# A change to a kernel

A Trainium2 kernel in Tile. Each change is traced through the code before it is run; then its result is given, and at the end why.

## The inputs

From the reference program:

~~~python
D_MODEL = 1024
BATCH = 1
SEQ = 512
DEPTH = 1
D_MIX = 2 * D_MODEL
D_POOL = D_MIX // 2
D_MLSTM = D_MIX - D_POOL
POOL_WINDOWS = (2, 4, 8, 16)
N_POOL_GROUPS = len(POOL_WINDOWS)
POOL_GROUP_DIM = D_POOL // N_POOL_GROUPS
N_HEADS = 4
HEAD_DIM = D_MLSTM // N_HEADS
QKV_BLOCK = 4
N_QKV_BLOCKS = D_MLSTM // QKV_BLOCK
CONV_WIDTH = 5
CHUNK = 128
N_DIRS = 2
EPS = 1e-6
NEG_INF = -1e30
DEPTH_2 = 2
N_MIXERS = 2
HEAD_DIM_2 = 64
ROPE_THETA = 10000.0
NORM_EPS = 1e-6
NSA_HEADS = 16
NSA_KV_HEADS = 4
CMP_LEN = 32
CMP_STRIDE = 16
CMP_HIDDEN = 256
SLC_LEN = 64
SLC_TOPK = 16
WIN_LEN = 512
FORCE_BONUS = 1e4
SLC_Q_CHUNK = 16
NSA_IN_DIM = NSA_HEADS * HEAD_DIM_2 + 6 * NSA_KV_HEADS * HEAD_DIM_2 + 3 * NSA_HEADS
SWA_HEADS = 16
SWA_KV_HEADS = 2
SWA_WINDOW = 128
SWA_IN_DIM = SWA_HEADS * HEAD_DIM_2 + 2 * SWA_KV_HEADS * HEAD_DIM_2
Q_BLOCK = 128
D_FF = 2816
CONV_WIDTH_2 = 3
N_A = (DEPTH_2 + 1) // 2
N_B = DEPTH_2 // 2
_drawn_inputs = setup_inputs
def setup_inputs(seed=0):
    out = dict(first_inputs(seed))
    for name, value in second_inputs(seed + 1).items():
        if name != "x":
            out[name + "_2"] = value
    return out
def setup_inputs(seed=0):
    import zlib
    import numpy as np
    out = dict(_drawn_inputs(seed))
    spreads = {}
    factors = {'conv_b': 3.187,
     'nsa_cmp_pe_2': 6.799,
     'nsa_gate_b_2': 3.787,
     'swa_b_qkv_2': 2.982,
     'swa_sinks_2': 59.28,
     'swa_b_o_2': 23.921,
     'ffn_conv_b_2': 3.977,
     'norm_mix_2': 6.056,
     'norm_ffn_2': 2.712,
     'norm_final_2': 7.768}
    for name, (base, spread) in spreads.items():
        noise = np.random.default_rng([zlib.crc32(name.encode()), seed]).standard_normal(out[name].shape)
        drawn = base * np.exp(spread * noise) if base else spread * noise
        out[name] = __import__('jax').numpy.asarray(drawn.astype(out[name].dtype))
    for name, factor in factors.items():
        out[name] = (out[name] * factor).astype(out[name].dtype)
    return out
~~~

## The kernel

This version passes the check below. Parts that the changes do not touch are left out, as marked.

~~~python
from contextlib import ExitStack
import numpy as np
import concourse.bacc as bacc
import concourse.bass as bass
import concourse.tile as tile
from concourse import mybir
from concourse.bass_utils import run_bass_kernel_spmd
from concourse.masks import make_identity
F32 = mybir.dt.float32
F32R = mybir.dt.float32r
BF16 = mybir.dt.bfloat16
I32 = mybir.dt.int32
AF = mybir.ActivationFunctionType
OP = mybir.AluOpType
AX = mybir.AxisListType.X
PSUM = bass.MemoryType.PSUM
D = 1024
T = 512
NT = 4
KC = 8
DFF = 2816
NF = DFF // 128
SEGS = ((0, 8), (8, 8), (16, 6))
EPS = 1e-6
NEG = -1e30
POOL_WINDOWS = (2, 4, 8, 16)
class Model:
    def __init__(self, ctx, tc, a, out, stop=None):
        self.ctx, self.tc, self.nc, self.a, self.out = ctx, tc, tc.nc, a, out
        nc = tc.nc
        self.uid = 0
        self.rot_ps = 0
        self.wpool = False
        con = self.con = ctx.enter_context(tc.tile_pool(name="con", bufs=1))
        self.per = ctx.enter_context(tc.tile_pool(name="per", bufs=1))
        self.wp = ctx.enter_context(tc.tile_pool(name="wp", bufs=1))
        self.ps = ctx.enter_context(tc.tile_pool(name="ps", bufs=1, space=PSUM))
        self.H = self.per.tile([128, KC, T], F32, name="H")
        self.first_loads()
        self.ident = con.tile([128, 128], F32, name="ident")
        make_identity(nc, self.ident)
        self.identb = con.tile([128, 128], BF16, name="identb")
        make_identity(nc, self.identb)
        self.ones = con.tile([128, 1], F32, name="ones")
        nc.gpsimd.memset(self.ones, 1.0)
    def first_loads(self):
        nc, a = self.nc, self.a
        vec = self.con.tile([128, a["vecs"].shape[1]], F32, name="vec")
        nc.scalar.dma_start(vec, a["vecs"])
        nc.sync.dma_start(self.H[:, 0:1, :], a["xT"][:, 0:1, :])
        self.first = self.unit(a["w_in"], 0)
        for k0, k1 in ((1, 2), (2, 4), (4, 6), (6, 8)):
            nc.sync.dma_start(self.H[:, k0:k1, :], a["xT"][:, k0:k1, :])
        self.vec, self.voff = vec, VOFF
    def v(self, name, i=0, n=1):
        o = self.voff[name][0] + i
        return self.vec[:, o:o + n]
    def n(self, s):
        self.uid += 1
        return f"{s}{self.uid}"
    def psum(self, tag, bufs, shape=(128, 512)):
        return self.ps.tile(list(shape), F32, name=self.n(tag), tag=tag, bufs=bufs)
    def mm_ps(self, shape=(128, 512)):
        return self.psum("mm", 2, shape)
    def tp_ps(self, shape=(128, 512)):
        return self.psum("tp", 2, shape)
    def s_ps(self, shape=(128, 512)):
        return self.psum("S", 3, shape)
    def o_ps(self, shape=(128, 512)):
        return self.psum("po", 1, shape)
    def wide_ps(self, shape=(128, 512)):
        self.rot_ps = (self.rot_ps + 1) % 6
        return (self.mm_ps, self.s_ps, self.s_ps, self.mm_ps, self.s_ps, self.o_ps)[self.rot_ps](shape)
    def raw(self, dram, i, cols=1024):
        r = self.wp.tile([128, 1024], F32, name=self.n("wr"), tag="wr", bufs=3)
        self.nc.sync.dma_start(r[:, :cols], dram[i])
        return r
    def unit(self, dram, i, cols=1024):
        nc = self.nc
        r = self.raw(dram, i, cols)
        h = self.wp.tile([128, 1024], F32R, name=self.n("wh"), tag="wh", bufs=3)
        l = self.wp.tile([128, 1024], F32R, name=self.n("wl"), tag="wl", bufs=3)
        nc.scalar.copy(h[:, :cols], r[:, :cols])
        (nc.gpsimd if self.wpool else nc.vector).tensor_tensor(l[:, :cols], r[:, :cols], h[:, :cols], op=OP.subtract)
        return h, l
    def mm3(self, ps, wh, wl, xh, xl, first, last):
        mm = self.nc.tensor.matmul
        mm(ps, wh, xh, start=first, stop=False)
        mm(ps, wh, xl, start=False, stop=False)
        mm(ps, wl, xh, start=False, stop=last)
    def linear(self, dram, i, xh, xl, nk=KC, m=128, wide=False, pre=None, n=T):
        wh, wl = pre or self.unit(dram, i, nk * m)
        ps = self.wide_ps() if wide else self.mm_ps()
        for k in range(nk):
            c = slice(k * m, (k + 1) * m)
            self.mm3(ps[:m, :n], wh[:, c], wl[:, c], xh[k], xl[k], k == 0, k == nk - 1)
        return ps
    def split(self, src, pool, tag, bufs, shape=(128, 512), scale=None):
        nc = self.nc
        h = pool.tile(list(shape), F32R, name=self.n(tag + "h"), tag=tag + "h", bufs=bufs)
        l = pool.tile(list(shape), F32R, name=self.n(tag + "l"), tag=tag + "l", bufs=bufs)
        self.split_into(h, l, src, scale)
        return h, l
    def split_into(self, h, l, src, scale=None):
        nc = self.nc
        if scale is None:
            nc.scalar.copy(h, src)
            nc.vector.tensor_tensor(l, src, h, op=OP.subtract)
        else:
            nc.scalar.activation(h, src, AF.Copy, scale=scale)
            nc.vector.scalar_tensor_tensor(l, src, scale, h, op0=OP.mult, op1=OP.subtract)
    def newton(self, var, n):
        nc, V = self.nc, self.nc.vector
        t = lambda s, d=F32: self.con.tile([128, n], d, name=self.n(s), tag=s, bufs=2)
        yi, y, hv, q = t("nwi", I32), t("nwy"), t("nwh"), t("nwq")
        V.tensor_single_scalar(yi, var.bitcast(I32), 1, op=OP.logical_shift_right)
        V.tensor_scalar(y.bitcast(I32), yi, -1, 0x5F3759DF, op0=OP.mult, op1=OP.add)
        V.tensor_scalar(hv, var, -0.5, None, op0=OP.mult)
        for it in range(3):
            V.tensor_tensor(q, y, y, op=OP.mult)
            V.tensor_tensor(q, q, hv, op=OP.mult)
            V.scalar_tensor_tensor(y, q, 1.5, y, op0=OP.add, op1=OP.mult)
        return y
    def colsum(self, acc):
        ps = self.tp_ps([128, NT])
        for j in range(NT):
            self.nc.tensor.matmul(ps[:, j:j + 1], acc[:, j * 128:(j + 1) * 128], self.ones,
                                  start=True, stop=True)
        return ps
    def bcast(self, col, out):
        ps = self.tp_ps()
        for j in range(NT):
            self.nc.tensor.matmul(ps[:, j * 128:(j + 1) * 128],
                                  col[:, j:j + 1].to_broadcast([128, 128]), self.ident,
                                  start=True, stop=True)
        self.nc.scalar.copy(out, ps)
    def rstd(self, acc):
        ps = self.colsum(acc)
        var = self.con.tile([128, NT], F32, name=self.n("var"), tag="var", bufs=2)
        self.nc.vector.tensor_scalar(var, ps, 1.0 / D, EPS, op0=OP.mult, op1=OP.add)
        return self.newton(var, NT)
    def xin(self, k, gain):
        nc = self.nc
        h = self.per.tile([128, T], F32R, name=self.n("xh"), tag="xh", bufs=KC)
        l = self.per.tile([128, T], F32R, name=self.n("xl"), tag="xl", bufs=KC)
        self.split_into(h, l, self.H[:, k, :], gain)
        return h, l
    def accsq(self, k, acc, scale=None):
        nc = self.nc
        dst = self.per.tile([128, T], F32, name=self.n("sq"), tag="sq", bufs=3)
        acc = dst if k == 0 else acc
        if scale is None:
            nc.scalar.activation(dst, self.H[:, k, :], AF.Square)
        else:
            nc.scalar.activation(dst, self.H[:, k, :], AF.Square, scale=scale)
        if k:
            e = nc.vector if k == KC - 1 else nc.gpsimd
            e.tensor_tensor(acc, acc, dst, op=OP.add)
        return acc
    def norm_x(self, gname):
        xs = [self.xin(k, self.v(gname, k)) for k in range(KC)]
        return [x[0] for x in xs], [x[1] for x in xs]
    def norm_r(self):
        acc = None
        for k in range(KC):
            acc = self.accsq(k, acc)
        y = self.rstd(acc)
        rb = self.per.tile([128, T], F32, name=self.n("rb"), tag="rb", bufs=1)
        self.bcast(y, rb)
        return rb
    def first_block(self):
        tc, nc, a = self.tc, self.nc, self.a
        V, G, S, PE = nc.vector, nc.gpsimd, nc.scalar, nc.tensor
        with ExitStack() as ctx:
            lp = ctx.enter_context(tc.tile_pool(name="l0", bufs=1))
            mxp = lp.tile([128, KC, T + 4], F32, name="mxp")
            cc = lp.tile([128, KC, T], F32, name="cc")
# ... lines 178 to 180 left out
            gp_ = l0g.enter_context(tc.tile_pool(name="l0g", bufs=1))
# ... lines 182 to 185 left out
            weff = gp_.tile([128, 16, 100], F32, name="weff")
            G.memset(weff, 0.0)
            for m in range(KC):
                ps = pre[m] if m < 2 else self.linear(a["w_in"], m, xh, xl, wide=True)
                V.tensor_tensor(mxp[:, m, 2:T + 2], ps, rb, op=OP.mult)
                acc = gp_.tile([128, T], F32, name=self.n("cv"), tag="cv", bufs=2)
# ... lines 192 to 206 left out
            with tc.tile_pool(name="l0a", bufs=1) as pp:
                self.pool_mixer(pp, xh, xl, rb)
            with tc.tile_pool(name="l0b", bufs=1) as hp:
                self.mlstm(hp, mxp, cc, xh, xl, rb)
    def fold_gates(self, gp_, weff):
        nc, a = self.nc, self.a
        V = nc.vector
        wg = gp_.tile([128, 24, 4, 16], F32, name="wg")
        co = gp_.tile([128, 24, 4], F32, name="co")
# ... lines 216 to 225 left out
    def gates(self, lp, pp, gps):
        nc = self.nc
        V, G, S, PE = nc.vector, nc.gpsimd, nc.scalar, nc.tensor
        t = lambda s: pp.tile([36, T], F32, name=s)
# ... lines 230 to 233 left out
        S.activation(ex, ex, AF.Exp, scale=-1.0)
        S.activation(ex, ex, AF.Ln, bias=1.0)
# ... lines 236 to 246 left out
        nmh = lp.tile([36, T], F32R, name="nmh")
        nml = lp.tile([36, T], F32R, name="nml")
        S.activation(nmh, M, AF.Copy, scale=-1.0)
        V.scalar_tensor_tensor(nml, M, -1.0, nmh, op0=OP.mult, op1=OP.subtract)
        identr = lp.tile([36, 36], F32R, name="identr")
# ... lines 252 to 257 left out
        gcol = lp.tile([128, NT, 36], F32, name="gcol")
        ecol = lp.tile([128, NT, 36], F32, name="ecol")
# ... lines 260 to 262 left out
    def pool_mixer(self, pp, xh, xl, rb):
        nc, a = self.nc, self.a
        V, G, S, PE = nc.vector, nc.gpsimd, nc.scalar, nc.tensor
        W = T + 16
        pinv = pp.tile([128, 4, 16], F32, name="pinv")
# ... lines 268 to 271 left out
        for g, w in enumerate(POOL_WINDOWS):
# ... lines 273 to 275 left out
            for i in range(2):
                ps = self.linear(a["w_in"], 8 + 4 * g + i, xh, xl, wide=True)
                up = pp.tile([128, W], F32, name=self.n("up"), tag="up", bufs=2)
# ... lines 279 to 282 left out
                for st in range(g + 1):
                    n = pp.tile([128, W], F32, name=self.n("sw"), tag="sw", bufs=3)
# ... lines 285 to 299 left out
            for i in range(2):
                m = 2 * g + i
                ps = self.linear(a["w_in"], 8 + 4 * g + 2 + i, xh, xl, wide=True)
                z = pp.tile([128, T], F32, name=self.n("pz"), tag="pz", bufs=3)
# ... lines 304 to 316 left out
    def mlstm(self, hp, mxp, cc, xh, xl, rb):
        nc, a = self.nc, self.a
        V, G, S, PE = nc.vector, nc.gpsimd, nc.scalar, nc.tensor
        gcol, ecol, nmh, nml, identr = self.gate_tiles
        ST = {}
        def qk(hd):
# ... lines 323 to 340 left out
            vh = hp.tile([128, NT, 258], F32R, name=self.n("vh"), tag="vh", bufs=2)
            vl = hp.tile([128, NT, 258], F32R, name=self.n("vl"), tag="vl", bufs=2)
# ... lines 343 to 353 left out
            mb = hp.tile([128, 2, T], F32, name=self.n("mb"), tag="mb", bufs=1)
# ... lines 355 to 362 left out
        def scores(hd):
            qh, ql, kh, kl, vh, vl, mb = ST[hd]
            P = {}
            for i in range(NT):
# ... lines 367 to 370 left out
                for d in range(2):
                    t0, t1 = (128 * i, T) if d == 0 else (0, 128 * (i + 1))
                    w = t1 - t0
                    e = hp.tile([128, T], F32, name=self.n("e"), tag="e", bufs=4)
# ... lines 375 to 381 left out
                    ph = hp.tile([128, w], F32R, name=self.n("ph"), tag=f"ph{d}{i}", bufs=1)
                    pl = hp.tile([128, w], F32R, name=self.n("pl"), tag=f"pl{d}{i}", bufs=1)
# ... lines 384 to 386 left out
        def values(hd, P):
            qh, ql, kh, kl, vh, vl, mb = ST[hd]
            mv = hp.tile([128, NT, 2], F32, name=self.n("mv"), tag="mv", bufs=2)
            hs = hp.tile([128, NT, 256], F32, name=self.n("hs"), tag="hs", bufs=1)
            for j in range(NT):
                num = []
                rd = hp.tile([128, 2], F32, name=self.n("rd"), tag="rd", bufs=2)
# ... lines 394 to 408 left out
                st = hp.tile([128, 6], F32, name=self.n("st"), tag="st", bufs=2)
# ... lines 410 to 412 left out
        def tail(hd, hs, mv):
            var = hp.tile([128, NT], F32, name=self.n("lv"), tag="lv", bufs=2)
# ... lines 415 to 426 left out
        def mz(m):
            ps = self.linear(a["w_in"], 24 + m, xh, xl)
            V.tensor_tensor(mxp[:, m, 2:T + 2], ps, rb, op=OP.mult)
        def silu(ms):
            for m in ms:
                z = mxp[:, m, 2:T + 2]
                self.tc.keep_in_program_order(S.activation(z, z, AF.Silu))
        qk(0)
        for hd in range(4):
            P = scores(hd)
# ... lines 437 to 455 left out
    def mm3h(self, ps, lh, ll, rh, rl, first, last):
        mm = self.nc.tensor.matmul
        mm(ps, lh, rh, start=first, stop=False)
        mm(ps, lh, rl, start=False, stop=False)
        mm(ps, ll, rh, start=False, stop=last)
    def mid_norm_x(self):
        V = self.nc.vector
        gg = self.con.tile([128, KC], F32, name="gg")
        V.tensor_tensor(gg, self.v("norm_out_g", 0, KC), self.v("norm_mix0", 0, KC), op=OP.mult)
        xh, xl = [], []
        for k in range(KC):
            h, l = self.xin(k, gg[:, k:k + 1])
            xh.append(h)
            xl.append(l)
        return xh, xl
    def mid_norm_r(self):
        V = self.nc.vector
        a1 = a2 = None
        for k in range(KC):
            a1 = self.accsq(k, a1)
            a2 = self.accsq(k, a2, self.v("norm_out_g", k))
        y1 = self.rstd(a1)
        ps = self.colsum(a2)
        v2 = self.con.tile([128, NT], F32, name="v2")
        V.tensor_tensor(v2, y1, y1, op=OP.mult)
        V.tensor_tensor(v2, v2, ps, op=OP.mult)
        V.tensor_scalar(v2, v2, 1.0 / D, EPS, op0=OP.mult, op1=OP.add)
        y2 = self.newton(v2, NT)
        V.tensor_tensor(y2, y2, y1, op=OP.mult)
        rb = self.per.tile([128, T], F32, name=self.n("rb"), tag="rb", bufs=1)
        self.bcast(y2, rb)
        return rb, y1
    def rot_half(self, pool, src):
        r = self.per.tile([128, T], F32, name=self.n("rot"), tag="sq", bufs=3)
        for b in range(4):
            self.nc.sync.dma_start(r[32 * b:32 * b + 32], src[32 * (b ^ 1):32 * (b ^ 1) + 32])
        return r
    def rope(self, pool, ps, cs, out, bias=None):
        V, G, S = self.nc.vector, self.nc.gpsimd, self.nc.scalar
        x = self.per.tile([128, T], F32, name=self.n("sq"), tag="sq", bufs=3)
        if bias is None:
            S.copy(x, ps)
        else:
            S.activation(x, ps, AF.Identity, bias=bias)
            ps = x
        r = self.rot_half(pool, x)
        G.tensor_tensor(r, r, cs[1], op=OP.mult)
        V.tensor_tensor(out, ps, cs[0], op=OP.mult)
        V.tensor_tensor(out, out, r, op=OP.add)
    def dup_k(self, kh, kl, kf, gp):
        V, S = self.nc.vector, self.nc.scalar
        s = slice(64 * gp, 64 * gp + 64)
        o = slice(64 - 64 * gp, 128 - 64 * gp)
        S.activation(kh[s], kf[s], AF.Copy, scale=0.125)
        V.scalar_tensor_tensor(kl[s], kf[s], 0.125, kh[s], op0=OP.mult, op1=OP.subtract)
        S.copy(kh[o], kh[s])
        S.copy(kl[o], kl[s])
    def stack_q(self, pool, qf, par, bufs):
        V, S = self.nc.vector, self.nc.scalar
        qs = pool.tile([128, T], F32R, name=self.n("qs"), tag="qs", bufs=bufs)
        s = slice(64 * par, 64 * par + 64)
        o = slice(64 - 64 * par, 128 - 64 * par)
        S.copy(qs[s], qf[s])
        V.tensor_tensor(qs[o], qf[s], qs[s], op=OP.subtract)
        return qs
    def stack_pair(self, pool, qf, bufs, lbufs):
        nc = self.nc
        a, b = [pool.tile([128, T], F32R, name=self.n("qs"), tag="qs", bufs=bufs) for _ in range(2)]
        lo = pool.tile([128, T], F32R, name=self.n("ql"), tag="ql", bufs=lbufs)
        self.split_into(a, lo, qf)
        for o, i in ((b[64:128], a[64:128]), (b[0:64], lo[64:128]), (a[64:128], lo[0:64])):
            nc.sync.dma_start(o.bitcast(F32), i.bitcast(F32))
        return [a, b]
    def v_nat(self, pool, vT, tag, bufs):
        nc = self.nc
        ps = self.tp_ps([128, NT, 2, 64])
        for j in range(NT):
            nc.tensor.transpose(ps[:, j], vT[:, j * 128:(j + 1) * 128], self.ident)
        v = pool.tile([128, NT, 2, 128], F32R, name=self.n(tag), tag=tag, bufs=bufs)
        self.split_into(v[:, :, :, 0:64], v[:, :, :, 64:128], ps)
        return v
    def attn_consts(self, pool):
        nc = self.nc
        G = nc.gpsimd
        self.caus = pool.tile([128, 128], BF16, name="caus")
        G.memset(self.caus, 0.0)
        G.affine_select(self.caus, self.caus, pattern=[[-1, 128]], base=0, channel_multiplier=1,
                        compare_op=OP.is_ge, fill=NEG)
    def pt_bank(self, pool, srcs):
        ps = self.tp_ps([128, 2, 2, 128])
        for x in range(2):
            for h in range(2):
                self.nc.tensor.transpose(ps[:, x, h, :], srcs[x][h], self.ident)
        return self.split(ps, pool, "pt", 3, shape=(128, 2, 2, 128))
    def pv(self, o, v, ph, pl, first, last):
        self.nc.tensor.matmul(o, v, ph, start=first, stop=False)
        self.nc.tensor.matmul(o, v, pl, start=False, stop=last)
    def o_evac(self, pool, po, oh, ol, jp, cp=None):
        nc = self.nc
        V, S = nc.vector, nc.scalar
        c = slice(256 * jp, 256 * jp + 256)
        t = pool.tile([128, 2, 128], F32, name=self.n("ot"), tag="ot", bufs=2)
        lo, hi = slice(0, 64), slice(64, 128)
        S.copy(t[lo], po[hi, :, 0, :])
        S.copy(t[hi], po[lo, :, 1, :])
        V.tensor_tensor(t[lo], po[lo, :, 0, :], t[lo], op=OP.add)
        V.tensor_tensor(t[hi], po[hi, :, 1, :], t[hi], op=OP.add)
        t = t.rearrange("p j q -> p (j q)")
        if cp is not None:
            V.tensor_tensor(t, cp[:, c], t, op=OP.add)
        self.split_into(oh[:, c], ol[:, c], t)
    def nsa(self):
        tc, nc, a = self.tc, self.nc, self.a
        V, G, S, PE = nc.vector, nc.gpsimd, nc.scalar, nc.tensor
        with tc.tile_pool(name="nsa", bufs=1) as ap:
            self.attn_consts(ap)
            cos = ap.tile([128, T], F32, name="cos")
            sin = ap.tile([128, T], F32, name="sin")
            bd = ap.tile([128, 4, 64], F32, name="bd")
            vbd = ap.tile([64, 4, 128], F32, name="vbd")
            gn = ap.tile([128, NT, 48], F32, name="gn")
            cmb = ap.tile([128, NT, 32], F32, name="cmb")
            rm = ap.tile([128, NT, 2], F32, name="rm")
            G.memset(bd, 0.0)
            G.memset(vbd, 0.0)
            G.memset(cmb, 0.0)
            G.affine_select(cmb, cmb, pattern=[[128, NT], [-16, 32]], base=-31, channel_multiplier=1,
# ... lines 583 to 589 left out
            X = {}
            pre = [self.linear(a["nsa_w"], i, xh, xl, wide=True) for i in range(2)]
# ... lines 592 to 595 left out
            pe = ap.tile([128, 2, 32], F32, name="pe")
            nc.scalar.dma_start(pe, a["cmp_pe"])
            w2 = ap.tile([128, 2, 2, 128], F32, name="w2", tag="pth", bufs=3)
            nc.scalar.dma_start(w2, a["cmp_w2"])
            K, VV, Q, O = {}, {}, {}, {}
            def kproj(hf, wide=False):
                for b in range(2):
                    ps = self.linear(a["nsa_w"], 4 + 8 * hf + b, xh, xl, wide=wide)
                    kf = ap.tile([128, T], F32, name=self.n("kf"), tag="kf", bufs=2)
                    self.rope(ap, ps, cs, kf)
                    for gp in range(2):
                        if b == 0:
                            K[2 * hf + gp] = [ap.tile([128, 2, T], F32R, name=self.n("kd"), tag=x, bufs=2)
                                              for x in ("kdh", "kdl")]
                        kh, kl = K[2 * hf + gp]
                        self.dup_k(kh[:, b], kl[:, b], kf, gp)
            def vproj(hf, wide=False):
                for b in range(2):
                    ps = self.linear(a["nsa_w"], 6 + 8 * hf + b, xh, xl, wide=wide)
                    vT = ap.tile([128, T], F32, name=self.n("vT"), tag="kf", bufs=2)
                    V.tensor_tensor(vT, ps, rb, op=OP.mult)
                    VV[b, hf] = self.v_nat(ap, vT, f"vn{b}", 1)
            def qproj(p, wide=False):
                g = p // 2
                ps = self.linear(a["nsa_w"], 8 + 8 * (p // 4) + p % 4, xh, xl, wide=wide)
                qf = ap.tile([128, T], F32, name=self.n("qf"), tag="kf", bufs=2)
                self.rope(ap, ps, cs, qf)
                q = [self.stack_q(ap, qf, par, 6) for par in range(2)]
                Q[p] = [q, qf]
            def cprobs(p):
                Q[p][1] = self.cmp_probs(ap, p, Q[p][1], bd, gn, cmb, rm)
            def cvals(p):
                Q[p][1] = self.cmp_vals(ap, p, Q[p][1], vbd)
            def att(fill):
                steps = [(p, j) for p in range(8) for j in range(NT)]
                P = {}
# ... lines 632 to 635 left out
                for n, (p, j) in enumerate(steps):
# ... lines 637 to 640 left out
                    if j == 0:
                        if p < 5:
                            oh = ap.tile([128, T], F32R, name=self.n("oh"), tag="oh", bufs=5)
                            ol = ap.tile([128, T], F32R, name=self.n("ol"), tag="ol", bufs=5)
                        else:
                            oh = self.per.tile([128, T], F32R, name=self.n("oh"), tag="xh", bufs=KC)
                            ol = self.per.tile([128, T], F32R, name=self.n("ol"), tag="xl", bufs=KC)
                        O[p] = (oh, ol)
                    if j % 2 == 0:
                        po = self.o_ps([128, 2, 2, 128])
                    self.nsa_vals(ap, p, j, P.pop(n), VV, po)
                    if j % 2 == 1:
                        self.o_evac(ap, po, oh, ol, j // 2, Q[p][1])
            def wo(hf, ms, wide=False):
                oh, ol = zip(*[O[4 * hf + i] for i in range(4)])
                for m in ms:
                    ps = self.linear_half(a["nsa_wo"], hf, m, oh, ol, wide)
                    V.tensor_tensor(self.H[:, m, :], ps, self.H[:, m, :], op=OP.add)
            def cproj(kv, pre=None):
                blk = [ap.tile([128, 8, 124], F32, name=self.n("blk"), tag="p", bufs=4) for _ in range(2)]
                for m in range(2):
                    ps = pre[m] if pre else self.linear(a["nsa_w"], 2 * kv + m, xh, xl, wide=True)
                    f = ap.tile([128, T], F32, name=self.n("cf"), tag="kf", bufs=2)
                    if kv == 0:
                        self.rope(ap, ps, cs, f)
                    else:
                        V.tensor_tensor(f, ps, rb, op=OP.mult)
                    self.cmp_blocks(blk, f, m, pe[:, kv])
                return blk
            def gate_proj():
                ps = self.linear(a["nsa_g"], 0, xh, xl, m=48, wide=True)
                gt = ap.tile([48, T], F32, name="gt", tag="kf", bufs=2)
                V.tensor_tensor(gt, ps[:48], rb[:48], op=OP.mult)
                V.tensor_scalar(gt, gt, self.v("nsa_gate_b")[:48], None, op0=OP.add)
                gp = self.tp_ps([128, NT, 48])
                for j in range(NT):
                    PE.transpose(gp[:, j, :], gt[:, j * 128:(j + 1) * 128], self.ident[:48, :48])
                S.activation(gn, gp, AF.Exp, scale=-1.0)
                V.tensor_scalar(gn, gn, 1.0, None, op0=OP.add)
                V.reciprocal(gn, gn)
            def settle():
                r1 = ap.tile([128, T], F32, name="r1", tag="kf", bufs=2)
                self.bcast(y1, r1)
                for k in range(KC):
                    V.scalar_tensor_tensor(self.H[:, k, :], self.H[:, k, :], self.v("norm_out_g", k), r1,
                                           op0=OP.mult, op1=OP.mult)
            bk = cproj(0, pre)
            bv = cproj(1)
            kproj(0, True)
            self.compress(ap, 0, bk, w2, bd, vbd)
            self.compress(ap, 1, bv, w2, bd, vbd)
            settle()
            gate_proj()
            vproj(0, True)
            qproj(0, True)
            cprobs(0)
            qproj(1)
            cvals(0)
            L = lambda f, *x: (lambda: f(*x))
# ... lines 700 to 702 left out
            add(0, 2, qproj, 2)
            add(0, 2, cvals, 1)
            add(1, 0, qproj, 3)
            add(1, 1, cprobs, 2)
            add(2, 0, qproj, 4)
            add(2, 1, cvals, 2)
            add(2, 1, cprobs, 3)
            add(2, 3, cvals, 3)
            add(3, 0, kproj, 1)
            add(3, 1, cprobs, 4)
            add(3, 3, qproj, 5)
            add(3, 3, cvals, 4)
            add(3, 3, cprobs, 5)
            add(4, 0, vproj, 1)
            add(4, 0, qproj, 6)
            add(4, 2, cvals, 5)
            add(4, 2, cprobs, 6)
            add(5, 1, qproj, 7)
            add(5, 1, cprobs, 7)
            add(5, 2, wo, 0, range(0, 2))
# ... lines 723 to 728 left out
            wo(1, range(8), True)
    def linear_half(self, dram, hf, m, xh, xl, wide=False):
        if m % 2 == 0:
            self.wo = self.unit(dram, 4 * hf + m // 2)
        ps = self.wide_ps() if wide else self.mm_ps()
        for k in range(4):
            c = slice((m % 2) * 512 + k * 128, (m % 2) * 512 + k * 128 + 128)
            self.mm3(ps, self.wo[0][:, c], self.wo[1][:, c], xh[k], xl[k], k == 0, k == 3)
        return ps
    def cmp_probs(self, ap, p, qf, bd, gn, cmb, rm):
        nc = self.nc
        V, G, S, PE = nc.vector, nc.gpsimd, nc.scalar, nc.tensor
        g = p // 2
        sh = [128, NT, 2, 32]
        pc = ap.tile(sh, F32, name=self.n("pc"), tag="pc", bufs=2)
        cs = self.tp_ps(sh)
        for j in range(NT):
            PE.matmul(cs[:, j], qf[:, j * 128:(j + 1) * 128], bd[:, g, :], start=True, stop=True)
        V.tensor_tensor(pc, cs, cmb[:, :, None, :].to_broadcast(sh), op=OP.add)
        mx = ap.tile([128, NT, 2], F32, name=self.n("cmx"), tag="cmx", bufs=2)
        V.tensor_reduce(mx, pc, axis=AX, op=OP.max)
        G.tensor_tensor(pc, pc, mx[:, :, :, None].to_broadcast(sh), op=OP.subtract)
        S.activation(pc, pc, AF.Exp)
        V.tensor_reduce(mx, pc, axis=AX, op=OP.add)
        V.reciprocal(mx, mx)
        gv = gn.rearrange("p j (h b) -> p j h b", b=3)
        V.tensor_tensor(mx, mx, gv[:, :, 2 * p:2 * p + 2, 0], op=OP.mult)
        V.tensor_tensor(mx, mx, rm, op=OP.mult)
        G.tensor_tensor(pc, pc, mx[:, :, :, None].to_broadcast(sh), op=OP.mult)
        return pc
    def cmp_vals(self, ap, p, pc, vbd):
        nc = self.nc
        S, PE = nc.scalar, nc.tensor
# ... lines 762 to 765 left out
        pct = self.per.tile([64, T], F32, name=self.n("pct"), tag="sq", bufs=3)
# ... lines 767 to 769 left out
        cpt = ap.tile([128, T], F32, name=self.n("cpt"), tag="cpt", bufs=2)
        S.copy(cpt, cp)
        return cpt
    def nsa_soft(self, ap, p, j, q, kv, gn):
        nc = self.nc
        V, G, S, PE = nc.vector, nc.gpsimd, nc.scalar, nc.tensor
# ... lines 776 to 778 left out
        nm = ap.tile([128, 2, 2, 2], F32, name=self.n("nm"), tag="nm", bufs=3)
        P = []
        for h in range(2):
            qj = q[h][:, j * 128:(j + 1) * 128]
            t2 = ap.tile([128, 2, T if j > 1 else 256], F32, name=self.n("p"), tag="p" if j > 1 else "p0", bufs=4)
# ... lines 784 to 807 left out
        for h in range(2):
            for b in range(2):
                t = P[2 * h + b]
                if b and h:
                    S.mul(t[:, :w], t[:, :w], nm[:, 1, h, b:b + 1])
                elif b:
# ... lines 814 to 817 left out
    def nsa_vals(self, ap, p, j, P, VV, po):
        g, hf = p // 2, p // 4
        blocks = [(b, i) for i in range(j + 1) for b in range(2)]
        for x in range(0, len(blocks), 2):
            two = blocks[x:x + 2]
            ph, pl = self.pt_bank(ap, [[P[2 * h + b][:, i * 128:(i + 1) * 128] for h in range(2)]
                                       for b, i in two])
            for y, (b, i) in enumerate(two):
                self.pv(po[:, j % 2], VV[b, hf][:, i, g % 2, :], ph[:, y], pl[:, y],
                        x + y == 0, x + y == len(blocks) - 1)
    def cmp_blocks(self, blk, f, m, pe):
        nc = self.nc
        for gp in range(2):
# ... lines 831 to 833 left out
            for lp in range(2):
                for hi in range(2):
                    e = nc.gpsimd if lp and hi else nc.vector
                    o = blk[hi][64 * lp:64 * lp + 64, :, g * 31:(g + 1) * 31]
                    pb = pe[s, 16 * hi + lp:16 * hi + 16:2]
                    e.tensor_tensor(o, fv[:, lp::2, hi:31 + hi], pb[:, :, None].to_broadcast([64, 8, 31]),
                                    op=OP.add)
    def compress(self, pool, kv, blk, w2, bd, vbd):
        nc, a = self.nc, self.a
        V, S, PE = nc.vector, nc.scalar, nc.tensor
        hps = [self.wide_ps([128, 124]) for _ in range(2)]
        for q in range(4):
            w = self.raw(a["cmp_w1"], 4 * kv + q)
            for jj in range(4):
                j = 4 * q + jj
                for m in range(2):
                    PE.matmul(hps[m], w[:, jj * 256 + m * 128:jj * 256 + m * 128 + 128], blk[j // 8][:, j % 8, :],
                              start=(j == 0), stop=(j == 15))
        x = pool.tile([128, 2, 124], F32, name=self.n("gx"), tag="pc", bufs=2)
        t = pool.tile([128, 2, 124], F32, name=self.n("gt_"), tag="pc", bufs=2)
        for m in range(2):
            S.copy(x[:, m], hps[m])
        V.tensor_tensor(t, x, x, op=OP.mult)
        V.tensor_scalar(t, t, 0.044715, 1.0, op0=OP.mult, op1=OP.add)
        V.tensor_tensor(t, t, x, op=OP.mult)
        S.activation(t, t, AF.Tanh, scale=0.7978845608028654)
        V.scalar_tensor_tensor(x, t, 1.0, x, op0=OP.add, op1=OP.mult)
        V.tensor_scalar(x, x, 0.5, None, op0=OP.mult)
        if kv == 0:
            ps = self.tp_ps([128, 4, 31])
            for m in range(2):
                PE.matmul(ps, w2[:, 0, m, :], x[:, m, :], start=(m == 0), stop=(m == 1))
            V.tensor_scalar(bd[0:64, :, 0:31], ps[0:64], 0.125, None, op0=OP.mult)
            V.tensor_scalar(bd[64:128, :, 32:63], ps[64:128], 0.125, None, op0=OP.mult)
        else:
            ps = self.tp_ps([31, 4, 64])
            for g in range(4):
                for m in range(2):
                    PE.matmul(ps[:, g, :], x[:, m, g * 31:(g + 1) * 31], w2[:, 1, m, 0:64],
                              start=(m == 0), stop=(m == 1))
            for h in range(2):
                V.tensor_copy(vbd[32 * h:32 * h + 31, :, h * 64:h * 64 + 64], ps)
    def swa_tables(self):
        tc, nc, a = self.tc, self.nc, self.a
        V, G = nc.vector, nc.gpsimd
        ap = self.swa_early = self.ctx.enter_context(tc.tile_pool(name="swae", bufs=1))
        prev = ap.tile([128, 128], BF16, name="prev")
        G.memset(prev, 0.0)
        G.affine_select(prev, prev, pattern=[[1, 128]], base=-1, channel_multiplier=-1,
                        compare_op=OP.is_ge, fill=NEG)
        self.attn_consts(ap)
        cos = ap.tile([128, T], F32, name="cos")
        sin = ap.tile([128, T], F32, name="sin")
        nc.scalar.dma_start(cos, a["rope"][0])
        nc.scalar.dma_start(sin, a["rope"][1])
        sk = ap.tile([128, 32], F32, name="sk")
        nc.scalar.dma_start(sk[:, 0:16], bass.AP(tensor=a["sinks"].tensor, offset=a["sinks"].offset,
                                              ap=[[0, 128], [1, 16]]))
        self.swa_tabs = (prev, cos, sin, sk)
    def swa(self):
        tc, nc, a = self.tc, self.nc, self.a
        V, G, S, PE = nc.vector, nc.gpsimd, nc.scalar, nc.tensor
        ep = self.swa_early
        prev, cos, sin, sk = self.swa_tabs
        with tc.tile_pool(name="swa", bufs=1) as ap:
            cs = (cos, sin)
            xh, xl = self.norm_x("norm_mix1")
            pre = [self.linear(a["swa_w"], i, xh, xl, wide=True) for i in range(2)]
            rb = self.norm_r()
            Q, O = {}, {}
            def proj(i, wide=False):
                ps = pre[i] if i < 2 else self.linear(a["swa_w"], i, xh, xl, wide=wide)
                t = ep.tile([128, T], F32, name=self.n("pj"), tag="pj", bufs=2)
                V.tensor_tensor(t, ps, rb, op=OP.mult)
                return t
            def qproj(p, wide=False):
                t = proj(2 + p, wide)
                qf = ap.tile([128, T], F32, name=self.n("qf"), tag="qf", bufs=2)
                self.rope(ep, t, cs, qf, bias=self.v("swa_b", p))
                if p:
                    Q[p] = self.stack_pair(ap, qf, 8, 2)
                else:
                    Q[p] = [self.stack_q(ap, qf, par, 8) for par in range(2)]
            def soft(p, j):
                kh, kl = K[p // 4]
# ... lines 919 to 931 left out
                nm = ap.tile([128, 2, 2], F32, name=self.n("nm"), tag="nm", bufs=4)
                V.tensor_reduce(nm[:, 0], sp[:, :, :w], axis=AX, op=OP.max, negate=True)
                t = ap.tile([128, 2, 256], F32, name=self.n("p"), tag="p", bufs=6)
# ... lines 935 to 942 left out
            def vals(p, j, t, po):
# ... lines 944 to 949 left out
                th = ap.tile([128, 2, 2, 128], F32R, name=self.n("pth"), tag="pth", bufs=3)
                tl = ap.tile([128, 2, 2, 128], F32R, name=self.n("ptl"), tag="ptl", bufs=3)
# ... lines 952 to 956 left out
            def att(fill, ahead):
                steps = [(p, j) for p in range(8) for j in range(NT)]
                P = [soft(*x) for x in steps[:ahead]]
                for n, (p, j) in enumerate(steps):
# ... lines 961 to 964 left out
                    if j == 0:
                        if p < 5:
                            oh = ap.tile([128, T], F32R, name=self.n("oh"), tag="oh", bufs=5)
                            ol = ap.tile([128, T], F32R, name=self.n("ol"), tag="ol", bufs=5)
                        else:
                            oh = self.per.tile([128, T], F32R, name=self.n("oh"), tag="xh", bufs=KC)
                            ol = self.per.tile([128, T], F32R, name=self.n("ol"), tag="xl", bufs=KC)
# ... lines 972 to 977 left out
            def wo(g, ms, wide=False):
                oh, ol = zip(*[O[4 * g + i] for i in range(4)])
                for m in ms:
                    ps = self.linear_half(a["swa_wo"], g, m, oh, ol, wide)
                    if g == 0:
                        V.scalar_tensor_tensor(self.H[:, m, :], ps, self.v("swa_b_o", m), self.H[:, m, :],
                                               op0=OP.add, op1=OP.add)
                    else:
                        V.tensor_tensor(self.H[:, m, :], ps, self.H[:, m, :], op=OP.add)
            t = proj(0, True)
            kf = ep.tile([128, T], F32, name="kf")
            self.rope(ep, t, cs, kf, bias=self.v("swa_b", 8))
            K = []
            for gp in range(2):
                K.append([ep.tile([128, T], F32R, name=self.n("kd"), tag=x + str(gp)) for x in ("kdh", "kdl")])
# ... lines 993 to 996 left out
            VV = self.v_nat(ep, t, "vn", 1)
            VZ = ap.tile([128, NT, 2, 128], F32R, name="vz")
# ... lines 999 to 1003 left out
            L = lambda f, *x: (lambda: f(*x))
# ... lines 1005 to 1018 left out
    def ffn(self, l):
        tc, nc, a = self.tc, self.nc, self.a
        V, G, S, PE = nc.vector, nc.gpsimd, nc.scalar, nc.tensor
        if l:
            self.fin = self.ctx.enter_context(tc.tile_pool(name="fin", bufs=1))
        with tc.tile_pool(name=f"ffn{l}", bufs=1) as fp:
# ... lines 1025 to 1028 left out
            def up(seg):
                f0, nf = SEGS[seg]
                gh, gl = [], []
                for f in range(f0, f0 + nf):
                    ps = pre[0] if f == 0 else self.linear(a[f"ffn_gu{l}"], 2 * f, xh, xl, wide=True)
                    t = fp.tile([128, T + 2], F32, name=self.n("fa"), tag="fa", bufs=2)
                    G.memset(t[:, 0:2], 0.0)
                    V.tensor_tensor(t[:, 2:T + 2], ps, rb, op=OP.mult)
                    c = fp.tile([128, T], F32, name=self.n("fc"), tag="fc", bufs=3)
# ... lines 1038 to 1048 left out
            def down(seg, g):
                f0, nf = SEGS[seg]
                for m in range(KC):
                    ps = self.linear(a[f"ffn_d{l}{seg}"], m, g[0], g[1], nk=nf, wide=True)
                    V.tensor_tensor(self.H[:, m, :], ps, self.H[:, m, :], op=OP.add)
            def down_last(g):
                nf = SEGS[2][1]
                for hf in range(2):
                    c = slice(256 * hf, 256 * hf + 256)
                    gh, gl = [[x[:, c] for x in g[i]] for i in range(2)]
                    for m in range(KC):
                        ps = self.linear(a[f"ffn_d{l}2"], m, gh, gl, nk=nf, wide=True, n=256)
                        V.tensor_tensor(self.H[:, m, c], ps[:, :256], self.H[:, m, c], op=OP.add)
                        if hf and m == 3:
                            self.final_half(0)
# ... lines 1064 to 1072 left out
    def final_half(self, hf):
        nc, fp = self.nc, self.fin
        V, G, S, PE = nc.vector, nc.gpsimd, nc.scalar, nc.tensor
# ... lines 1076 to 1078 left out
        for k in range(KC):
            d = fp.tile([128, W], F32, name=self.n("fs"), tag="fs", bufs=3)
# ... lines 1081 to 1085 left out
        ps = self.tp_ps([128, nb])
        for j in range(nb):
            PE.matmul(ps[:, j:j + 1], acc[:, j * 128:(j + 1) * 128], self.ones, start=True, stop=True)
        var = self.con.tile([128, nb], F32, name=self.n("fv"), tag="fv", bufs=2)
# ... lines 1090 to 1095 left out
        rb = fp.tile([128, W], F32, name=self.n("frb"), tag="frb", bufs=2)
# ... lines 1097 to 1107 left out
    def final(self):
        self.final_half(1)
    def dump(self):
        for k in range(KC):
            self.nc.sync.dma_start(self.out[k * 128:(k + 1) * 128, :], self.H[:, k, :])
VECS = [("norm_in_g", 8), ("conv_w", 40), ("conv_b", 8), ("skip_w", 8), ("mh_norm_w", 8), ("pool_scale", 8),
# ... lines 1114 to 1116 left out
VOFF = {}
# ... lines 1118 to 1121 left out
def _build(tc, a, out, stop=None):
    with ExitStack() as ctx:
        m = Model(ctx, tc, a, out)
        stages = [m.first_block, m.nsa, lambda: (m.swa_tables(), m.ffn(0)), m.swa, lambda: m.ffn(1), m.final]
        n = len(stages) if stop is None else stop
        for s in stages[:n]:
            s()
        if n < len(stages):
            m.dump()
def _cols(x):
    x = np.asarray(x).reshape(-1, 128)
    return np.ascontiguousarray(x.T)
def _tiles(w, m=128):
    k, n = w.shape
    return np.ascontiguousarray(
        w.reshape(k // 128, 128, n // m, m).transpose(2, 1, 0, 3).reshape(n // m, 128, (k // 128) * m))
def _halves(w):
    x = w.reshape(2, 4, 128, 4, 2, 128).transpose(0, 3, 2, 4, 1, 5)
    return np.ascontiguousarray(x.reshape(8, 128, 1024))
def _blockdiag(w):
    out = np.zeros((128, 8, 128), w.dtype)
    b = w.reshape(8, 32, 4, 4)
    for n in range(32):
        out[4 * n:4 * n + 4, :, 4 * n:4 * n + 4] = b[:, n].transpose(1, 0, 2)
    return out.reshape(128, 1024)
def layout(i):
    i = {k: np.asarray(x) for k, x in i.items()}
    A = {}
# ... lines 1150 to 1160 left out
    bd = np.stack([_blockdiag(x) for x in (hd[0].transpose(0, 2, 1), hd[1].transpose(0, 2, 1), hd[2])]).reshape(3, 128, 4, 256)
# ... lines 1162 to 1184 left out
    for hf in range(2):
# ... lines 1186 to 1198 left out
    w2 = i["nsa_cmp_w2_2"][0].reshape(2, 2, 128, 64).transpose(2, 0, 1, 3)
# ... lines 1200 to 1226 left out
def _body(tc, *aps, names, stop=None):
    _build(tc, dict(zip(names, aps[:-1])), aps[-1], stop)
def kernel(**inputs):
    A = layout(inputs)
    names = list(A)
    nc = bacc.Bacc("TRN2", target_bir_lowering=False, num_devices=1, dynamic_dma_scratch_size=4096)
    aps = [nc.dram_tensor(n, A[n].shape, mybir.dt.from_np(A[n].dtype), kind="ExternalInput").ap() for n in names]
    out = nc.dram_tensor("out", (D, T), F32, kind="ExternalOutput").ap()
    with tile.TileContext(nc) as tc:
        _body(tc, *aps, out, names=names)
    if not nc.is_finalized():
        nc.finalize()
    r = run_bass_kernel_spmd(nc, [A], core_ids=[0])
    return np.ascontiguousarray(r.results[0]["out"].T)[None]
~~~

## The check

Each version is built for the chip and then run in the instruction-level simulator with its race detector on. The run must end, and the outputs must be finite and agree with the reference within bounds. A version can fail by a data race, a semaphore race, a deadlock, NaN or inf, wrong values, a read of memory that it has not written, or a refusal by the build. The simulator fills memory that was never written with NaN and refuses most reads of bytes that still belong to an earlier tile. Tile gives a tile its slot at its first write; tiles of one tag take their slots in the order in which the code first writes them, while other ready work may be reordered; a deadlock over slots is found when the kernel is built. The race detector takes semaphore waits and drains, with what follows from them, as order. Queue order serves between TensorE's matmuls and transposes, except in the row-tile case below; on another engine it does not order a compute instruction's write after an earlier compute instruction's read, whatever the distance. It also counts as data races, when nothing orders them, two engines on one PSUM bank and 32-partition quadrant, reads included; two matmuls from different row tiles of one tiling mode into one bank and quadrant; and two Pool instructions in which different Q7 cores both read or both write the same 16 partitions, the cores being counted from each operand's start partition. A wait on an engine's compute instruction covers its earlier compute instructions. Most reads of SBUF or PSUM bytes last written under another tensor's name are refused, padding included.

## Change 1, to the kernel above

~~~diff
--- before.py
+++ after.py
@@ -31,6 +31,7 @@
         self.uid = 0
         self.rot_ps = 0
         self.wpool = False
+        self.banks = 6
         con = self.con = ctx.enter_context(tc.tile_pool(name="con", bufs=1))
         self.per = ctx.enter_context(tc.tile_pool(name="per", bufs=1))
         self.wp = ctx.enter_context(tc.tile_pool(name="wp", bufs=1))
@@ -69,10 +70,10 @@
     def o_ps(self, shape=(128, 512)):
         return self.psum("po", 1, shape)
     def wide_ps(self, shape=(128, 512)):
-        self.rot_ps = (self.rot_ps + 1) % 6
+        self.rot_ps = (self.rot_ps + 1) % self.banks
         return (self.mm_ps, self.s_ps, self.s_ps, self.mm_ps, self.s_ps, self.o_ps)[self.rot_ps](shape)
     def raw(self, dram, i, cols=1024):
-        r = self.wp.tile([128, 1024], F32, name=self.n("wr"), tag="wr", bufs=3)
+        r = self.wp.tile([128, 1024], F32, name=self.n("wr"), tag="wr", bufs=4)
         self.nc.sync.dma_start(r[:, :cols], dram[i])
         return r
     def unit(self, dram, i, cols=1024):
@@ -587,8 +588,8 @@
             nc.scalar.dma_start(cos, a["rope"][0])
             nc.scalar.dma_start(sin, a["rope"][1])
             xh, xl = self.mid_norm_x()
-            X = {}
-            pre = [self.linear(a["nsa_w"], i, xh, xl, wide=True) for i in range(2)]
+            self.banks = 5
+            pre = [self.linear(a["nsa_w"], i, xh, xl, wide=True) for i in range(3)]
             rb, y1 = self.mid_norm_r()
             for t in (cos, sin):
                 V.tensor_tensor(t, t, rb, op=OP.mult)
@@ -598,8 +599,8 @@
             w2 = ap.tile([128, 2, 2, 128], F32, name="w2", tag="pth", bufs=3)
             nc.scalar.dma_start(w2, a["cmp_w2"])
             K, VV, Q, O = {}, {}, {}, {}
-            def kproj(hf, wide=False):
-                for b in range(2):
+            def kproj(hf, b=None, wide=False):
+                for b in range(2) if b is None else (b,):
                     ps = self.linear(a["nsa_w"], 4 + 8 * hf + b, xh, xl, wide=wide)
                     kf = ap.tile([128, T], F32, name=self.n("kf"), tag="kf", bufs=2)
                     self.rope(ap, ps, cs, kf)
@@ -609,8 +610,8 @@
                                               for x in ("kdh", "kdl")]
                         kh, kl = K[2 * hf + gp]
                         self.dup_k(kh[:, b], kl[:, b], kf, gp)
-            def vproj(hf, wide=False):
-                for b in range(2):
+            def vproj(hf, b=None, wide=False):
+                for b in range(2) if b is None else (b,):
                     ps = self.linear(a["nsa_w"], 6 + 8 * hf + b, xh, xl, wide=wide)
                     vT = ap.tile([128, T], F32, name=self.n("vT"), tag="kf", bufs=2)
                     V.tensor_tensor(vT, ps, rb, op=OP.mult)
@@ -620,7 +621,10 @@
                 ps = self.linear(a["nsa_w"], 8 + 8 * (p // 4) + p % 4, xh, xl, wide=wide)
                 qf = ap.tile([128, T], F32, name=self.n("qf"), tag="kf", bufs=2)
                 self.rope(ap, ps, cs, qf)
-                q = [self.stack_q(ap, qf, par, 6) for par in range(2)]
+                if p > 1:
+                    q = self.stack_pair(ap, qf, 6, 1)
+                else:
+                    q = [self.stack_q(ap, qf, par, 6) for par in range(2)]
                 Q[p] = [q, qf]
             def cprobs(p):
                 Q[p][1] = self.cmp_probs(ap, p, Q[p][1], bd, gn, cmb, rm)
@@ -656,10 +660,11 @@
                 for m in ms:
                     ps = self.linear_half(a["nsa_wo"], hf, m, oh, ol, wide)
                     V.tensor_tensor(self.H[:, m, :], ps, self.H[:, m, :], op=OP.add)
-            def cproj(kv, pre=None):
+            def cproj(kv):
                 blk = [ap.tile([128, 8, 124], F32, name=self.n("blk"), tag="p", bufs=4) for _ in range(2)]
                 for m in range(2):
-                    ps = pre[m] if pre else self.linear(a["nsa_w"], 2 * kv + m, xh, xl, wide=True)
+                    i = 2 * kv + m
+                    ps = pre[i] if i < 3 else self.linear(a["nsa_w"], i, xh, xl, wide=True)
                     f = ap.tile([128, T], F32, name=self.n("cf"), tag="kf", bufs=2)
                     if kv == 0:
                         self.rope(ap, ps, cs, f)
@@ -684,23 +689,36 @@
                 for k in range(KC):
                     V.scalar_tensor_tensor(self.H[:, k, :], self.H[:, k, :], self.v("norm_out_g", k), r1,
                                            op0=OP.mult, op1=OP.mult)
-            bk = cproj(0, pre)
+            bk = cproj(0)
             bv = cproj(1)
-            kproj(0, True)
-            self.compress(ap, 0, bk, w2, bd, vbd)
-            self.compress(ap, 1, bv, w2, bd, vbd)
+            kproj(0, 0, True)
+            ck = self.compress(ap, 0, bk, w2, bd, vbd)
+            cv = self.compress(ap, 1, bv, w2, bd, vbd)
+            kproj(0, 1, True)
+            next(ck)
+            gate_proj()
+            next(ck)
+            vproj(0, 0, True)
+            next(ck)
+            vproj(0, 1, True)
+            next(ck)
             settle()
-            gate_proj()
-            vproj(0, True)
             qproj(0, True)
+            next(cv)
+            next(ck)
+            qproj(1, True)
+            next(cv)
             cprobs(0)
-            qproj(1)
+            qproj(2, True)
+            next(cv)
+            next(cv)
+            next(cv)
+            self.banks = 6
             cvals(0)
             L = lambda f, *x: (lambda: f(*x))
             fill = {}
             add = lambda p, j, f, *x: fill.setdefault(4 * p + j, []).append(L(f, *x))
             add(0, 1, cprobs, 1)
-            add(0, 2, qproj, 2)
             add(0, 2, cvals, 1)
             add(1, 0, qproj, 3)
             add(1, 1, cprobs, 2)
@@ -841,24 +859,26 @@
     def compress(self, pool, kv, blk, w2, bd, vbd):
         nc, a = self.nc, self.a
         V, S, PE = nc.vector, nc.scalar, nc.tensor
-        hps = [self.wide_ps([128, 124]) for _ in range(2)]
+        hps = self.o_ps([128, 2, 124])
         for q in range(4):
             w = self.raw(a["cmp_w1"], 4 * kv + q)
             for jj in range(4):
                 j = 4 * q + jj
                 for m in range(2):
-                    PE.matmul(hps[m], w[:, jj * 256 + m * 128:jj * 256 + m * 128 + 128], blk[j // 8][:, j % 8, :],
-                              start=(j == 0), stop=(j == 15))
+                    PE.matmul(hps[:, m], w[:, jj * 256 + m * 128:jj * 256 + m * 128 + 128], blk[j // 8][:, j % 8, :],
+                              start=(j == 0 and m == 0), stop=(j == 15 and m == 1))
+            if q < 3:
+                yield
         x = pool.tile([128, 2, 124], F32, name=self.n("gx"), tag="pc", bufs=2)
         t = pool.tile([128, 2, 124], F32, name=self.n("gt_"), tag="pc", bufs=2)
-        for m in range(2):
-            S.copy(x[:, m], hps[m])
+        S.copy(x, hps)
         V.tensor_tensor(t, x, x, op=OP.mult)
         V.tensor_scalar(t, t, 0.044715, 1.0, op0=OP.mult, op1=OP.add)
         V.tensor_tensor(t, t, x, op=OP.mult)
         S.activation(t, t, AF.Tanh, scale=0.7978845608028654)
         V.scalar_tensor_tensor(x, t, 1.0, x, op0=OP.add, op1=OP.mult)
         V.tensor_scalar(x, x, 0.5, None, op0=OP.mult)
+        yield
         if kv == 0:
             ps = self.tp_ps([128, 4, 31])
             for m in range(2):
@@ -873,6 +893,7 @@
                               start=(m == 0), stop=(m == 1))
             for h in range(2):
                 V.tensor_copy(vbd[32 * h:32 * h + 31, :, h * 64:h * 64 + 64], ps)
+        yield
     def swa_tables(self):
         tc, nc, a = self.tc, self.nc, self.a
         V, G = nc.vector, nc.gpsimd
~~~

### Trace

1. The hunks, in order.
- `self.banks = 6`: a new attribute.
- `wide_ps` rotates modulo `self.banks`; with 5, `o_ps` (tag `po`) leaves the rotation. Tag `wr` goes from 3 to 4 slots.
- `self.banks = 5`; `pre` holds three PSUM tiles.
- `kproj` and `vproj` can run one `b` at a time (tags `kf`, `kdh`, `kdl`, `vn0`, `vn1`).
- `qproj` uses `stack_pair` for p > 1 (tag `qs`, new tag `ql`, three DMAs).
- `cproj` takes `pre[0..2]`.
- The prologue is interleaved with `next(ck)` and `next(cv)`; `cprobs(0)` and `qproj(2)` move ahead of the later parts of `cv`.
- `compress` becomes a generator; `hps` is one `po` tile with new start/stop flags; tags `pc` and `tp` are taken at new points.

2. Do the `next` calls match the yields? The yields come after q=0, 1, 2, after the gelu, and after the final block, five in all. `ck` gets five calls and `cv` five, so both run to the last `yield` without StopIteration. `bd` is written at the fifth `next(ck)`, before `cprobs(0)`; `vbd` at the fifth `next(cv)`, before `cvals(0)`.

3. Can three `pre` tiles be held until `rb` exists? The rotation is mm, S, S, mm, S; a leftover `rot_ps` of 5 gives 6 % 5 = 1. Any three neighbours take at most two `mm` (2 slots) and two `S` (3 slots). `mid_norm_r` uses only `tp_ps` through `colsum` and `bcast`, which closes the question.

4. Are two groups in one bank sound? `hps` is 2 × 124 × 4 = 992 bytes, inside one bank. At j=0, m=0 `start` is set. The Trainium skill, "PSUM — Partial Sum Buffer", states that this clears the written-bits of the whole bank on the written quadrants, and that later groups on disjoint columns overwrite where the bit is clear. So j=0, m=1 overwrites columns 124 to 247; j=8 and j=15 add in both halves. All outputs cover 128 partitions. While `banks` is 5 nothing else takes `po`. `cv`'s `hps` waits for `S.copy(x, hps)` of `ck`, which the fourth `next(ck)` issues earlier. The sums come out right.

5. Does `stack_pair` give the layout of `stack_q`? `stack_q` par 0 has hi on partitions 0:64 and lo on 64:128; par 1 has hi on 64:128 and lo on 0:64. `stack_pair` writes `a` as hi of `qf`, then `b[64:128]` from `a[64:128]`, `b[0:64]` from `lo[64:128]`, and `a[64:128]` from `lo[0:64]`. That matches, and both tiles are fully written under their own names. The third DMA overwrites what the first reads; both name tile `a`, so Tile's write-after-read tracking orders them. All operands are SBUF with equal dtype after `bitcast(F32)`. Tag `qs` holds 2+2+2 = 6 tiles for p=0, 1, 2, its slot count.

6. Does tag `kf` (2 slots) jam? After `r1` come `qf` of p=0 and p=1. `cprobs(0)` reads the first and frees it; `qf` of p=2 takes that slot. `add(0, 1, cprobs, 1)` frees the second before `add(1, 0, qproj, 3)`, and `add(1, 1, cprobs, 2)` precedes `add(2, 0, qproj, 4)`. Never more than two are live. `kproj(0, 1, True)` finds `K[0]` and `K[1]` from the b=0 call.

7. Tag `pc` (`bufs=2`), first writes in code order:
- `ck`'s `x` takes slot 0 and `t` slot 1. `t` is last read by `V.scalar_tensor_tensor(x, t, 1.0, x, ...)`, `x` by the matmuls of the fifth `next(ck)`. Both come free.
- `cprobs(0)`: `V.tensor_tensor(pc, cs, cmb...)` takes a slot. This tile is returned into `Q[0][1]` and handed to `cmp_vals` by `cvals(0)`, so it lives until then.
- Fourth `next(cv)`: `S.copy(x, hps)` takes the other slot.
- `V.tensor_tensor(t, x, x, op=OP.mult)` needs a third slot.

In the passing code both `compress` calls ended before `cprobs(0)`. Now `t` waits for `x` or `pc`. `x` cannot go, since it is rewritten from `t`. Only the reads of `pc` in `cvals(0)` can free a slot, and the code places them after the fifth `next(cv)`.

8. Can those reads be pulled ahead? `pc` is [128, 4, 2, 32] and `pct` is [64, T], a move across partitions, and `cmp_vals` binds only `S, PE`. A TensorE read writes PSUM, so it needs a PSUM tile. The lines of `cmp_vals` that name its tag are left out. Tag by tag:
- `tp`: the earlier tile is `ps = self.tp_ps([31, 4, 64])`, first written by matmuls on `x` after the gelu. The cycle is `t` → `pc` release → `cmp_vals` tile → `cv`'s `ps` → `x` → `t`.
- `mm`, `S` or `po`: the earlier tiles belong to `qproj` or are `hps`, none of which waits on `t`, so a reordering could free the slot.

Every printed transpose (`v_nat`, `pt_bank`, `gate_proj`) writes a `tp_ps` tile. The printed lines show three live tiles wanted on two slots in code order, and no line that releases one in time.

9. SBUF during `nsa`, bytes per partition. `per`: H 16384, xh and xl 32768, sq 6144, rb 2048 = 57344. `wp`: wr 16384, wh and wl 24576 = 40960. `nsa`: caus 256, cos and sin 4096, bd 1024, vbd 2048, gn 768, cmb 512, rm 32, pe 256, pth and ptl 12288, kf 4096, kd 16384, vn 8192, qs 12288, ql 2048, oh and ol 20480, p 16384, p0 8192, pc 2048, cmx 64, cpt 4096, ot 2048, nm 96 = 117696. The sum is 216000 against 229376 − 4096 = 225280, leaving 9280 for `con` (772 plus `vec` and small statistics). The printed tiles fit. For the other stages, which also carry the 4096 extra bytes of `wr`, the total cannot be formed.

10. Remaining places. `settle` rewrites `H` after `xin` and `accsq` have read it; `y1` stays in its `nwy` slot because no `newton` call lies in between. The four `blk` tiles fill tag `p` until q=3 of each generator, before `att` asks for a slot. `w2` holds one `pth` slot until the fifth `next(cv)`. Each `wr` tile is consumed inside the `next` that loads it. `gn` is written by `gate_proj()` before `cprobs(0)` reads it.

11. Weighing. Steps 2 to 6 and 10 close. A lack of SBUF in a stage with unprinted tiles is possible only. The shortage on tag `pc` stands on printed lines: `pc` of `cprobs(0)`, and `x` and `t` of `cv`, on two slots, with the releasing read placed after the work that needs the slot. The one escape is a reordering through a PSUM tag other than `tp`. The forecast is a deadlock over slots, found at the build, with `V.tensor_tensor(t, x, x, ...)` of `cv` never receiving a slot.

Verdict before the run: it deadlocks (chance of passing: 12 in 100).

### Result

The version deadlocked.

~~~text
DeadlockException: Deadlock detected!
Tile gt_785_4196 (needed by I-4198, InstTensorTensor from kernel.py::875) is waiting for a slot of tag 'pc' of pool 'nsa' (bufs=2); all of that tag's slots are held by gx784_4195, pc769_4109.
Tile p846_4460 (needed by I-4467, InstActivation from kernel.py::821) is waiting for a slot of tag 'p0' of pool 'nsa' (bufs=4); all of that tag's slots are held by p792_4227, p794_4236, p797_4252, p799_4261.
Tile S877_4605 (needed by I-4606, InstMatmult from kernel.py::804) is waiting for a slot of tag 'S' of pool 'ps' (bufs=3); all of that tag's slots are held by S847_4461, S849_4470, S875_4596.
Tile mm1020_5236 (needed by I-5237, InstMatmult from kernel.py::89) is waiting for a slot of tag 'mm' of pool 'ps' (bufs=2); all of that tag's slots are held by mm866_4550, mm939_4882.
Tile wh1116_5695 (needed by I-5697, InstTensorCopy from kernel.py::84) is waiting for a slot of tag 'wh' of pool 'wp' (bufs=3); all of that tag's slots are held by wh1018_5232, wh1029_5286, wh1081_5533.
Tile wr1244_6292 (needed by I-6293, InstDMACopy from kernel.py::77) is waiting for a slot of tag 'wr' of pool 'wp' (bufs=4); all of that tag's slots are held by wr1115_5693, wr1122_5734, wr1129_5775, wr1217_6159.
If the tiles on a line above must be live at the same time, raise bufs= for their tag or give some of them another tag.
  line 1256, in kernel: with tile.TileContext(nc) as tc:
~~~

## Trying a fix

Step 7 found it: gt_785_4196, for I-4198, is `t` of `cv`; gx784_4195 is its `x`, and pc769_4109 comes from `cprobs(0)`. Moving `cprobs(0)` ahead of the fourth `next(cv)` set it off. The repair supplies a third `pc` slot, keeping the interleaving.

~~~diff
--- before.py
+++ after.py
@@ -759,5 +759,5 @@
         g = p // 2
         sh = [128, NT, 2, 32]
-        pc = ap.tile(sh, F32, name=self.n("pc"), tag="pc", bufs=2)
+        pc = ap.tile(sh, F32, name=self.n("pc"), tag="pc", bufs=3)
         cs = self.tp_ps(sh)
         for j in range(NT):
@@ -870,6 +870,6 @@
             if q < 3:
                 yield
-        x = pool.tile([128, 2, 124], F32, name=self.n("gx"), tag="pc", bufs=2)
-        t = pool.tile([128, 2, 124], F32, name=self.n("gt_"), tag="pc", bufs=2)
+        x = pool.tile([128, 2, 124], F32, name=self.n("gx"), tag="pc", bufs=3)
+        t = pool.tile([128, 2, 124], F32, name=self.n("gt_"), tag="pc", bufs=3)
         S.copy(x, hps)
         V.tensor_tensor(t, x, x, op=OP.mult)
~~~

Three slots hold the tile of `cprobs(0)`, `x` and `t` together; `cv` then ends and `cvals(0)` releases the first. The extra slot costs 1024 bytes per partition, so step 9's sum becomes 217024 of 225280, leaving 8256 for `con`. Later `cprobs` and `cvals` calls need at most two slots. The message's other lines lie later in the code and likely only queue behind this one. A fault hidden by the deadlock, in `stack_pair` or in space, remains possible. Chance of passing: 86 in 100.

The patched version passed the check.

The run confirms that a third `pc` slot ends the deadlock and that the rest of the change passes the check; the patched version was not run on a chip. The patch cures the fault, gives up 1024 bytes per partition in `nsa` and keeps every interleaving. Placing `cprobs(0)` and then `qproj(2)` behind the fourth `next(cv)` would, in code order, keep at most two tiles live on `pc` and on `kf`, at the cost of part of the new order; it was not run. Moving `cprobs(0)` alone would put `qproj(2)` ahead of the read that frees its `kf` slot.

## Why change 1 failed

The deciding rule comes from the code and the message: three tiles live at once cannot share two slots. The readers in `cvals(0)` did not run ahead, likely because their PSUM tile queues behind `ps = self.tp_ps([31, 4, 64])`; the message does not name that link.

The `tag="pc"` lines also stand in the passing kernel, where both `compress` calls ended before `cprobs(0)`. The exception is raised while `TileContext` schedules.

On a chip. The build stops while the instructions are being ordered, so no program exists and nothing reaches a chip.

The trace in hindsight. Step 7 decided it. Two remarks in step 10 are false. "No `newton` call lies in between": `y2 = self.newton(v2, NT)` follows `y1`, and `nwy` has two slots, one for each. "Fill tag `p` until q=3": `blk[0]` is last read at j=7, in q=1. Step 8 rested on left-out lines of `cmp_vals`; the result shows that no reordering freed the slot, without naming the PSUM tag. Step 9's sums recount correctly, and its 4096-byte reserve matches the `dynamic_dma_scratch_size=4096` that `kernel` passes to `bacc.Bacc`. The SBUF doubt is settled, since the patched version keeps four `wr` slots, adds 1024 bytes and passes. The trace named no second fault, and the run showed none.

To carry over. When a change reorders work, through `yield` or otherwise, list every tag that the moved work shares with other work and count, in the new code order, the tiles live at once against `bufs`. Include tiles that are returned and read only by a later call. A count above `bufs` becomes a deadlock only where the release itself waits, for example through data or through a tag's order, on the tile that lacks the slot.
